# A change to a kernel

A Trainium2 kernel in raw Bass. Each change is traced through the code before it is run; then its result is given, and at the end why.

## The inputs

From the reference program:

~~~python
D_MODEL = 1024
BATCH = 1
SEQ = 512
DEPTH = 2
GRID_W = 64
CTX_LEN = 256
HEAD_DIM = 64
A_HEADS = 8
A_KV_HEADS = 2
C_HEADS = 8
C_KV_HEADS = 2
WINDOW = 128
BLOCK = 128
BRANCH_WIDTH = A_HEADS * HEAD_DIM
B_WIDTH = BRANCH_WIDTH
CONV_W = 3
N_BRANCH = 3
N_MOD = 6
ROPE_THETA = 10000.0
PEER_HEADS = 8
N_KEYS = 128
N_EXPERTS = N_KEYS * N_KEYS
PEER_TOPK = 16
PEER_QDIM = 256
PEER_BLOCK = 128
IN_COLS = (A_HEADS + 2 * A_KV_HEADS + C_HEADS + 2 * C_KV_HEADS) * HEAD_DIM + 3 * B_WIDTH + N_BRANCH * D_MODEL
DEEPNORM_ALPHA = (2 * DEPTH) ** 0.25
DEEPNORM_BETA = (8 * DEPTH) ** -0.25
LN_EPS = 1e-6
RMS_EPS = 1e-6
NEG_INF = -1e30
ATTN_SCALE = HEAD_DIM ** -0.5
kernel_name = 'hybrid_dit_gqa_conv_swa_peer'
_drawn_inputs = setup_inputs
def setup_inputs(seed: int = 0) -> dict:
    key = jax.random.key(seed)
    ks = jax.random.split(key, 21)
    L = DEPTH
    D = D_MODEL
    def nrm(k, shape, scale):
        return jax.random.normal(k, shape, jnp.float32) * scale
    return {
        'x': nrm(ks[0], (BATCH, SEQ, D), 1.0),
        'c': nrm(ks[1], (BATCH, D), 1.0),
        'ctx': nrm(ks[2], (BATCH, CTX_LEN, D), 1.0),
        'c_ctx': nrm(ks[3], (D,), 1.0),
        'w_mod': nrm(ks[4], (L, D, N_MOD * D), 0.5 * D ** -0.5),
        'b_mod': nrm(ks[5], (L, N_MOD * D), 0.02),
        'w_in': nrm(ks[6], (L, D, IN_COLS), D ** -0.5),
        'q_norm': 1.0 + nrm(ks[7], (L, HEAD_DIM), 0.02),
        'k_norm': 1.0 + nrm(ks[8], (L, HEAD_DIM), 0.02),
        'conv_w': nrm(ks[9], (L, CONV_W, B_WIDTH), CONV_W ** -0.5),
        'sink': nrm(ks[10], (L, C_HEADS), 0.5),
        'w_branch': nrm(ks[11], (L, N_BRANCH, BRANCH_WIDTH, D), DEEPNORM_BETA * BRANCH_WIDTH ** -0.5),
        'w_out': nrm(ks[12], (L, D, D), DEEPNORM_BETA * D ** -0.5),
        'ln1_g': 1.0 + nrm(ks[13], (L, D), 0.02),
        'ln1_b': nrm(ks[14], (L, D), 0.02),
        'w_pq': nrm(ks[15], (L, D, PEER_HEADS * PEER_QDIM), D ** -0.5),
        'sub_keys': nrm(ks[16], (L, PEER_HEADS, 2, N_KEYS, PEER_QDIM // 2), (PEER_QDIM // 2) ** -0.5),
        'u_tab': nrm(ks[17], (L, N_EXPERTS, D), D ** -0.5),
        'v_tab': nrm(ks[18], (L, N_EXPERTS, D), DEEPNORM_BETA * PEER_HEADS ** -0.5),
        'ln2_g': 1.0 + nrm(ks[19], (L, D), 0.02),
        'ln2_b': nrm(ks[20], (L, D), 0.02),
    }
def setup_inputs(seed=0):
    import zlib
    import numpy as np
    out = dict(_drawn_inputs(seed))
    spreads = {}
    factors = {'ctx': 8.0, 'c_ctx': 7.128, 'b_mod': 7.952, 'q_norm': 8.0, 'k_norm': 8.0, 'sink': 64.0}
    for name, (base, spread) in spreads.items():
        noise = np.random.default_rng([zlib.crc32(name.encode()), seed]).standard_normal(out[name].shape)
        drawn = base * np.exp(spread * noise) if base else spread * noise
        out[name] = __import__('jax').numpy.asarray(drawn.astype(out[name].dtype))
    for name, factor in factors.items():
        out[name] = (out[name] * factor).astype(out[name].dtype)
    return out
~~~

## The kernel

This version passes the check below. Parts that the changes do not touch are left out, as marked.

~~~python
from contextlib import ExitStack
import concourse.bass as bass
from concourse import mybir
P = 128
D = 1024
KD = D // P
LAYERS = 2
LAT, CTX = 4, 2
TILES = LAT + CTX
TOK = TILES * P
HD = 64
HEADS = 8
KV = 2
BW = HEADS * HD
BC = BW // P
SCALE = HD ** -0.5
ALPHA = (2 * LAYERS) ** 0.25
EPS = 1e-6
NEG = -1e30
LOWEST = -3.4e38
PH = 8
TOPK = 16
NK = 128
EXPERTS = NK * NK
PAIR = 2 * TOPK
UR, VR = 6, 8
NS = 3
LEAD = 3
LAG = 2
BEHIND = 36
EARLY = 12
ORDER = [(0, 4), (0, 5), (0, 0), (0, 1), (0, 2), (0, 3), (1, 0), (1, 1), (1, 2), (1, 3)]
FIRST = (0, TILES)
COUNT = (TILES, LAT)
KEYS = [(0, (4, 5)), (0, (2, 3)), (0, (0, 1)), (1, (4, 5)), (1, (0, 1)), (1, (2,)), (1, (3,))]
LATE = 6
FOLDED = (0, 6)
QUERIES = [(0, 4, False), (0, 0, False), (0, 2, True), (1, 0, False), (1, 2, True)]
CONVS = [(0, 4, 2, 256, 0), (0, 0, 2, 258, 0), (0, 2, 0, 258, 2), (1, 0, 2, 258, 0), (1, 2, 0, 258, 2)]
EDGES = {("xt", 1, 0): 1, ("xt", 2, 1): 2, ("qx", 2): 3, ("xt", 4, 1): 4, ("xt", 5, 0): 5, ("qx", 4): 6}
EDGES_FOR_CONV = (0, 1, 3, 5, 6)
BRANCHES = (1, 2, 0)
GROUP_CHUNKS = ((0, 1, 2, 3, 4, 5), (0, 1, 2, 3, 4, 5), (0, 1, 2, 3)) * 2 + ((4, 5), (4, 5))
OPENING = (0, 3, 2, 5, 1, 4)
SPLIT = 6
SH1, SC1, G1, SH2, SC2, G2 = range(6)
MODS = 12
BY_PRODUCT = (0, 1, 2, 3) + tuple(range(MODS + 4, 2 * MODS))
BLOCKS = [(0, b) for b in range(16, 48)] + [(1, b) for b in range(16)]
GROUPS_BY_DOT = len(BLOCKS) // 4
ASKED_TOGETHER = ((4, 5), (8, 9))
ENDED_TOGETHER = ((4, 5), (8, 9))
TEAMS = ((0,), (1,), (2, 3), (4, 5), (6, 7), (8, 9))
F32 = mybir.dt.float32
U32 = mybir.dt.uint32
ALU = mybir.AluOpType
ACT = mybir.ActivationFunctionType
AX = mybir.AxisListType.X
T_G1, T_L1G, T_L1B, T_G2, T_L2G, T_L2B, NROWS = 0, 2, 3, 4, 6, 7, 8
E_G2, E_L2G, E_L2B = range(3)
ROWS = ((E_G2, T_G2 + 1, 0), (E_L2G, T_L2G, 0), (E_L2B, T_L2B, 0), (E_G2, T_G2, 0),
        (E_G2, T_G2, 1), (E_L2G, T_L2G, 1), (E_L2B, T_L2B, 1))
def rows_for_end(n):
    return 3 if n < 2 else 4 if n < 6 else 7
def asks(n):
    return all(n != second for _, second in ASKED_TOGETHER)
def asked_with(n):
    return next((second for first, second in ASKED_TOGETHER if first == n), None)
def queries_asked(j):
    return sum(PH for n in range(j // PH) if asks(n)) + (j % PH if asks(j // PH) else 0)
def ended_with(m):
    return next((pair for pair in ENDED_TOGETHER if m in pair), (m,))
def team_of(m):
    g = next(g for g, tiles in enumerate(TEAMS) if m in tiles)
    return g, TEAMS[g].index(m)
def keys_job(j):
    tiles = KEYS[j][1]
    return ([[("xt", j, i)] for i in range(len(tiles))] + [[("kvp", j, part)] for part in range(4)] + [[("kvv", j)]]
            + [[("kvr", j, i)] for i in range(len(tiles))] + [[("kvt", j)]])
def queries_job(j):
    return ([[("qx", j)]] + [[("qp", j, 0, part)] for part in range(4)] + [[("qs", j), ("qp", j, 1, 0)]]
            + [[("qr", j, 0, 0), ("qp", j, 1, 1)], [("qr", j, 0, 1), ("qp", j, 1, 2)], [("qp", j, 1, 3)], [("qt", j, 0)]]
            + [[("qr", j, 1, 0)], [("qr", j, 1, 1)], [("qt", j, 1)]])
def conv_job(j):
    return [[("cv", j, st)] for st in range(16)]
def attention(pairs):
    out = [[] for _ in range(4 * len(pairs) + 3)]
    for i, (m, q) in enumerate(pairs):
        out[4 * i].append(("sc", m, q))
        for off, kind in ((0, "va"), (2, "yc")):
            if i:
                out[4 * i + off].append((kind,) + pairs[i - 1])
        for off, kind in ((1, "mx"), (2, "ex"), (3, "rs"), (3, "tp"), (3, "ev")):
            out[4 * i + off].append((kind, m, q))
    out[-3].append(("va",) + pairs[-1])
    out[-1].append(("yc",) + pairs[-1])
    return out
def near_part(*tiles):
    return attention([(m, q) for m in tiles for q in range(4)])
def attention_alone(m):
    order = ("sc4 sc5 mx4 ex4 mx5 rs4 tp4 ev4 ex5 sc6 rs5 tp5 ev5 va4 mx6 yc4 sc7 ex6 va5 mx7 yc5 rs6 tp6 ev6 ex7 "
             "va6 rs7 yc6 tp7 ev7 va7 yc7").split()
    return [[(s[:2], m, int(s[2:]))] for s in order]
def merge_first(g):
    out = []
    tiles = TEAMS[g]
    for e in range(6):
        for part in GROUP_CHUNKS[e]:
            out.append([("gp", g, e, part)])
            if e % 3 and part == 1:
                out[-1] += [("ml", m, e - 1) for m in tiles]
            if part == 4:
                out[-1] += [("sg", m, e) for m in tiles]
        if e % 3 == 2:
            out[-1] += [("sg", m, e) for m in tiles]
    return out
def merge_opening():
    out = []
    for at, e in enumerate(OPENING):
        for part in GROUP_CHUNKS[e]:
            out.append([("gp", 0, e, part)])
            if at and OPENING[at - 1] % 3 < 2 and part == 1:
                out[-1].append(("ml", 0, OPENING[at - 1]))
            if part == 4:
                out[-1].append(("sg", 0, e))
        if e % 3 == 2:
            out[-1].append(("sg", 0, e))
    return out + [[("ml", 0, OPENING[-1])]]
def merge_last(m):
    out = [[("ga", m, 0, 0)], [("ga", m, 0, 1)], [("ga", m, 1, 0), ("mk", m, 0)], [("ga", m, 1, 1)],
           [("mt", m, 0), ("mk", m, 1)], [("wo", m, 0)], [("wo", m, 1)], [("mt", m, 1), ("wo", m, 2)]]
    out += [[("wo", m, 3)], [("wo", m, 4)], [("rw", m, 0), ("wo", m, 5)], [("wo", m, 6)], [("rc", m), ("wo", m, 7)]]
    return out + [[("on", m, 0)], [("rw", m, 1), ("on", m, 1)]] + [[("on", m, st)] for st in range(2, 7)]
def merge_last_of_two(a, b):
    out = [[("ga", a, 0, 0)], [("ga", a, 0, 1)], [("ga", a, 1, 0), ("mk", a, 0), ("mk", b, 0)], [("ga", a, 1, 1)],
           [("mt", a, 0), ("mt", b, 0), ("mk", a, 1), ("mk", b, 1)], [("mt", a, 1), ("mt", b, 1)], [("rw", a, 0)], [("rc", a)]]
    out += [[("wo", a, k)] for k in range(KD)]
    out += [[("on", b, 0), ("on", a, 0)], [("rw", a, 1), ("on", a, 1)]] + [[("on", a, st)] for st in range(2, 7)]
    return out + [[("on", b, st)] for st in range(1, 7)]
def opening():
    out = [[("xp", 0, 0)], [("xp", 0, 1)]] + modulations(range(4)) + [[("xt", 0, 0)], [("xt", 0, 1)]]
    cv = iter(conv_job(0))
    keys, asked = keys_job(0), queries_job(0)
    def conv(*beside):
        return next(cv) + list(beside)
    out += keys[2:6]
    out += [conv(("kvv", 0)), conv(("kvr", 0, 0)), conv(("kvr", 0, 1)), conv(), conv(), [("kvt", 0)]]
    out += asked[1:5] + [[("qs", 0), ("qp", 0, 1, 0)], [("qr", 0, 0, 0), ("qp", 0, 1, 1)], [("qr", 0, 0, 1), ("qp", 0, 1, 2)],
                         [("qp", 0, 1, 3)]]
    out += [conv(), [("qt", 0, 0)], conv(("qr", 0, 1, 0)), conv(("qr", 0, 1, 1)), [("qt", 0, 1)]] + list(cv)
    beside = merge_opening()
    near = attention([(0, q) for q in range(8)])
    for i in range(max(len(near), len(beside))):
        if i < len(beside):
            out.append(beside[i])
        if i < len(near):
            out.append(near[i])
    out += merge_last(0)
    long = [g for g in out if any(d[0] in ("kvp", "cv", "qp", "gp", "wo") for d in g)]
    for i in range(len(BLOCKS)):
        long[1 + i * (len(long) - 9) // len(BLOCKS)].append(("md", i))
    last = next(i for i, g in enumerate(out) if ("md", 31) in g)
    out[last].append(("tab", 0))
    return out
def modulations(which):
    which = list(which)
    return ([[("mod", b, 0)] + ([("mod", which[i - 1], 1)] if i else []) for i, b in enumerate(which)]
            + [[("mod", which[-1], 1)]])
def plan():
    out = []
    def alone(groups):
        for g in groups:
            out.append((None, list(g)))
    def spread_over(at, groups, lo, hi):
        for i, g in enumerate(groups):
            at.setdefault(lo + i * (hi - lo) // len(groups), []).extend(g)
    def lead(n):
        l = ORDER[n][0]
        alone([[("turn", n)]])
        for jj, st in ((0, 0), (0, 1), (0, 2), (1, 0), (0, 3), (1, 1), (1, 2), (0, 4), (2, 0), (1, 3), (2, 1), (2, 2), (1, 4)):
            alone([[("lead", l, jj, st)]])
            if (jj, st) == (0, 2):
                alone([[("hn", n)]])
    def ending(*tiles):
        far = attention([(m, q) for m in tiles for q in range(4, 8)])
        return far + (merge_last(*tiles) if len(tiles) == 1 else merge_last_of_two(*tiles))
    alone(opening())
    lead(0)
    def hosted(n):
        at = {}
        def put(groups, lo, hi):
            spread_over(at, groups, lo, hi)
        if n == 0:
            put(near_part(1) + merge_first(1) + ending(1), 0, 62)
            put(keys_job(1), 62, 74)
            put([[("turn", 1)], [("row", 0)], [("row", 1)], [("row", 2)]], 74, 78)
            put(keys_job(2) + queries_job(1) + conv_job(1), 78, 126)
        elif n == 1:
            put(near_part(2, 3) + merge_first(2) + ending(2), 0, 84)
            put([[("turn", 2)]], 84, 85)
            put(ending(3), 86, 126)
        elif n == 2:
            put(queries_job(2)[0:1], 0, 1)
            put(queries_job(2)[1:] + conv_job(2), 10, 40)
            put(near_part(4, 5), 44, 78)
            put([[("turn", 3)], [("row", 3)]], 78, 80)
            put(merge_first(3), 82, 126)
        elif n == 3:
            put(ending(4, 5), 0, 66)
            put(keys_job(3), 66, 82)
            put([[("turn", 4)], [("turn", 5)]], 82, 85)
            put(modulations(BY_PRODUCT[4:]), 84, 126)
        elif n == 4:
            put(keys_job(4) + queries_job(3), 46, 80)
            put(near_part(6), 90, 126)
        elif n == 5:
            put([[("tab", 1)]], 20, 21)
            put(keys_job(5) + conv_job(3), 42, 66)
            put(near_part(7) + merge_first(4), 70, 128)
        elif n == 6:
            put([[("nk", 0)]], 0, 1)
            put(ending(7), 1, 26)
            put(queries_job(4)[0:1], 26, 27)
            put(queries_job(4)[1:] + conv_job(4), 33, 68)
            put([[("turn", 7)], [("row", 4)], [("row", 5)], [("row", 6)]], 74, 78)
            put(near_part(8, 9) + merge_first(5)[0:16], 79, 126)
        elif n == 7:
            put(merge_first(5)[16:], 0, 28)
            put(ending(8, 9), 28, 82)
            put([[("turn", 8)], [("turn", 9)]], 82, 85)
        if n + 1 < FIRST[ORDER[n][0]] + COUNT[ORDER[n][0]]:
            put([[("hn", n + 1)]], 127, 128)
        return at
    for l in range(LAYERS):
        for S in range(P * COUNT[l] + BEHIND + 8):
            n = FIRST[l] + S // P
            at = hosted(n) if S % P == 0 and S // P < COUNT[l] else at if S % P else {}
            out.append(((l, S), at.get(S % P, [])))
        if l == 0:
            alone(keys_job(LATE) + attention_alone(SPLIT) + merge_last(SPLIT))
            lead(SPLIT)
    return out
ENDS = {"kvt": "kv", "on": "out", "turn": "turn", "hn": "hn", "row": "row", "tab": "tab", "sg": "sg", "ml": "ml", "mt": "mt",
        "ev": "ev", "yc": "yc", "mod": "mod", "qt": "q", "cv": "cv", "nk": "nk"}
LAST = {"on": 6, "mod": 1, "qt": 1, "cv": 15}
def stages_before(steps):
    count = dict.fromkeys(ENDS.values(), 0)
    out = {}
    for _, beside in steps:
        for d in beside:
            out[d] = dict(count)
            if d[0] in ENDS and (d[0] not in LAST or d[2] == LAST[d[0]]):
                count[ENDS[d[0]]] += 1
    return out
def number_among(steps):
    count, out = {}, {}
    for _, beside in steps:
        for d in beside:
            count[d[0]] = out[d] = count.get(d[0], 0) + 1
    return out
def chunk_counts(steps):
    used, n = {}, 0
    for at, beside in steps:
        if at:
            l, S = at
            i, k = divmod(S, TOPK)
            j = PH * FIRST[l] + i
            if k in (8, 9) and i + LEAD < PH * COUNT[l] and asks((j + LEAD) // PH):
                n += 1
                used["q", j + LEAD, k - 8] = n
        for d in beside:
            if d[0] == "mod" and d[2] == 0:
                n += 4
            elif d[0] in ("kvp", "qp", "gp", "ga", "wo") or d[0] == "cv" and d[2] % 4 < 3:
                n += 1
            elif d[0] == "lead" and d[3] == 0:
                n += 2
                used["q", PH * FIRST[d[1]] + d[2], 1] = n
            used[d] = n
    return used
def chunk_order(steps):
    out = []
    for at, beside in steps:
        if at:
            l, S = at
            i, k = divmod(S, TOPK)
            j = PH * FIRST[l] + i
            if k in (8, 9) and i + LEAD < PH * COUNT[l] and asks((j + LEAD) // PH):
                out.append(("q", j + LEAD, k - 8))
        for d in beside:
            if d[0] == "mod" and d[2] == 0:
                out += [("mod", d[1], part) for part in range(4)]
            elif d[0] in ("kvp", "qp", "gp", "ga", "wo"):
                out.append(d)
            elif d[0] == "cv" and d[2] % 4 < 3:
                out.append(("cv", d[1], 3 * (d[2] // 4) + d[2] % 4))
            elif d[0] == "lead" and d[3] == 0:
                out += [("q", PH * FIRST[d[1]] + d[2], part) for part in range(2)]
    return out
def couples(order):
    place, last = [], []
    opened = {}
    for n, d in enumerate(order):
        couple = d[:-1] + (d[-1] // 2,)
        if d[-1] % 2 == 0:
            opened[couple] = len(last)
            last.append(n)
        u = opened[couple]
        last[u] = n
        place.append((u, d[-1] % 2))
    return place, [n + 1 for n in last]
def slots():
    m_at, u_at, v_at, users = {}, {}, {}, {}
    turns = {"u": 0, "v": 0}
    def take(ring, size, who):
        slot = (ring, turns[ring] % size)
        turns[ring] += 1
        earlier = users.setdefault(slot, [])
        earlier.append(who)
        return slot + (len(earlier), earlier[-2] if len(earlier) > 1 else None)
    for i in range(len(BLOCKS)):
        m_at[i] = take("v", VR, ("block_dots", 2 * i + 2))
    for l in range(LAYERS):
        r0, n = P * FIRST[l], P * COUNT[l]
        for S in range(n + BEHIND):
            if S < n:
                u_at[r0 + S] = take("u", UR, ("dots_done", r0 + S + 1))
            if S >= BEHIND:
                row = r0 + S - BEHIND
                ring = "u" if S >= n and (S - n) % (UR + VR) >= VR else "v"
                v_at[row] = take(ring, UR if ring == "u" else VR, ("v_used", row + 1))
    return m_at, u_at, v_at
class Chain:
    def __init__(self, eng, sem):
        self.eng, self.sem, self.k = eng, sem, 0
    def inc(self, ins):
        ins.then_inc(self.sem, 1)
        self.k += 1
    def wait(self):
        self.eng.wait_ge(self.sem, self.k)
class Waits:
    def __init__(self, eng, sems):
        self.eng, self.sems, self.seen = eng, sems, {}
    def wait_ge(self, name, n):
        if n > self.seen.get(name, 0):
            self.eng.wait_ge(self.sems[name], n)
            self.seen[name] = n
def hybrid_dit_peer(nc, x, ctx, cc, c_rows, w_mod, w_modt, b_mod, w_qkv, q_norm, k_norm, conv_w, sink, w_conv, w_gb,
                    w_out, ln, w_pq, sub_keys, u_tab, v_tab, rope_c, rope_s, out):
    with ExitStack() as stack:
        def sb(name, shape, dt=F32):
            return stack.enter_context(nc.sbuf_tensor(name, shape, dt))
        def sem(name):
            return stack.enter_context(nc.semaphore(name))
        x_all = sb("x_all", [P, TILES, D])
        rows = sb("rows", [P, 3, D])
        cols = sb("cols", [P, LAYERS, KD, NROWS])
        wring = sb("wring", [P, NS, 2 * D])
        keys = sb("keys", [P, 2 * PH, P])
        ur = sb("ur", [P, UR, D])
        vr = sb("vr", [P, VR, D])
        hn = sb("hn", [P, D])
        hT = sb("hT", [P, KD, 2, P])
        spread = sb("spread", [P, 2, PAIR, 32])
        kT = sb("kT", [P, 2, TOK])
        vals = sb("vals", [P, 2, TILES, P])
        ident = sb("ident", [P, P])
        iota16 = sb("iota16", [P, TOPK])
        pick_mask = sb("pick_mask", [P, 8, 32])
        tri = sb("tri", [P, 2, P])
        ropec = sb("ropec", [P, LAT, HD])
        ropes = sb("ropes", [P, LAT, HD])
        qn = sb("qn", [P, LAYERS, HD])
        kn = sb("kn", [P, LAYERS, HD])
        sinks = sb("sinks", [P, LAYERS, HEADS])
        nsink = sb("nsink", [P, LAYERS, HEADS])
        convw = sb("convw", [P, LAYERS, BC, 3])
        ccol = sb("ccol", [P, KD, 2])
        csig = sb("csig", [P, KD, 2])
        csilu = sb("csilu", [P, KD, 32])
        bias_t = sb("bias_t", [P, LAYERS, 48])
        mod_t = sb("mod_t", [P, LAYERS, 48, 2])
        ln_t = sb("ln_t", [P, 4 * LAYERS, KD])
        msb = sb("msb", [P, 2, P])
        kss = sb("kss", [P, 2, KV])
        qss = sb("qss", [P, 2, HEADS])
        mx = sb("mx", [P, 2, 2, 2])
        nm = sb("nm", [P, 2, 2])
        sums = sb("sums", [P, 2, 3, 2])
        total = sb("total", [P, 2, 2])
        rec = sb("rec", [P, 2, 2])
        fold = sb("fold", [P, 3, 2, KD])
        stats = sb("stats", [P, 2, 2, 6])
        mv = sb("mv", [P, 2, 2])
        sd_m = sb("sd_m", [P, 3])
        sd_e = sb("sd_e", [P, 3])
        q_kept = x_all[:, LAT:TILES, :].rearrange("p t (h q) -> p (t h) q", q=2 * P)
        qT_sb = sb("qT_sb", [P, 2, P])
        sc = [sb(f"sc{b}", [P, 2, P]) for b in range(2)]
        work = sb("work", [P, 2, TOPK * TOPK])
        cand = work[:, 0, :].rearrange("p (a b) -> p a b", b=TOPK)
        cand2 = work[:, 1, :].rearrange("p (a b) -> p a b", b=TOPK)
        sc2 = work[:, 1, :].rearrange("p (a b) -> p a b", b=P)
        eq = work[:].rearrange("p t (a b) -> p (t a) b", b=TOPK)
        gates = sb("gates", [P, PH * TOPK])
        v16 = sb("v16", [P, 2, TOPK])
        i16 = sb("i16", [P, 2, TOPK], U32)
        i16f = sb("i16f", [P, 2, TOPK])
        top = sb("top", [P, TOPK])
        pos = sb("pos", [P, TOPK], U32)
        ab = sb("ab", [P, 2, TOPK], U32)
        abf = sb("abf", [P, 2, TOPK])
        sel = sb("sel", [P, 2, TOPK])
        ntop = sb("ntop", [P, 1])
        te = sb("te", [P, TOPK])
        tsum = sb("tsum", [P, 2])
        idx = sb("idx", [P, PH * TOPK], U32)
        idxf = sb("idxf", [P, 2, PAIR])
        idxT = sb("idxT", [P, 3, PAIR], U32)
        dots = sb("dots", [P, 2, TOPK])
        gl = sb("gl", [P, TOPK])
        coef = sb("coef", [P, 2, PAIR])
        q_all = sb("q_all", [P, 2, 2, BC, P])
        edges = sb("edges", [P, KD, 2])
        AK = 36.25
        arena = sb("arena", [P, int(AK * 256)])
        def region(kb, *shape):
            n = 1
            for v in shape:
                n *= v
            a0 = int(kb * 256)
            assert a0 + n <= AK * 256, (kb, shape)
            v = arena[:, a0:a0 + n]
            if len(shape) == 2:
                return v.rearrange("p (a b) -> p a b", b=shape[1])
            if len(shape) == 3:
                return v.rearrange("p (a b c) -> p a b c", b=shape[1], c=shape[2])
            return v
# ... lines 439 to 458 left out
        def first(lo, *shape):
            n = 1
            for v in shape:
                n *= v
            v = spare[:, lo:lo + n]
            return v.rearrange("p (a b) -> p a b", b=shape[1]) if len(shape) == 2 else v
# ... lines 465 to 470 left out
        def gate_sums(m):
            return mrow0 if m == 0 else mrow[team_of(m)[1]]
        def far_gates(m):
            return sga0 if m == 0 else sga[team_of(m)[1]]
        def gate_of(m, e):
            return (sg if m else sg0)[place_of(m, e)]
        def sums_turned(m):
            return mT[place_ended(m)] if m else mT0
        def side(m):
            return ORDER[m][1] % 2
        def turned_of(m, k):
            return xTg[:, k, 2 + side(m) * P:2 + (side(m) + 1) * P]
        def conv_of(m):
            return yb_all[:, side(m)]
        def far_of(m):
            return yfar0 if m == 0 else yfar[place_ended(m)]
        def asked_of(m, q):
            return q_all[:, 0 if q >= 4 else 1, side(m)]
        def conv_buffers(j):
            return (xbs, zb, ycv) if j else (xbs0, zb0, ycv0)
        def place_ended(m):
            return ended_with(m).index(m)
        def far_bank(m, hf):
            if m in FOLDED:
                return (5, 3)[hf]
            return 5 + 2 * hf if len(ended_with(m)) == 1 else 4 + 2 * hf + place_ended(m)
        def turned_bank(m, hf):
            return 4 + hf if len(ended_with(m)) == 1 else 4 + 2 * hf + place_ended(m)
        def out_bank(m):
            return 6 if len(ended_with(m)) == 1 else 4 + 2 * place_ended(m)
        def merge_bank(m, e):
            return 2 * place_of(m, e) + (4 if m else 0)
# ... lines 503 to 506 left out
        ps = stack.enter_context(nc.psum_tensor("ps", [P, 8 * BW], F32))
        def bank(b, lo=0, hi=BW):
            return ps[:, b * BW + lo:b * BW + hi]
        def near_scores(b, lo, hi):
            return ps[:, b * BW:(b + 4) * BW].rearrange("p (h n) -> p h n", h=2)[:, :, lo:hi]
        def far_scores(b):
            return bank(b + 1).rearrange("p (h n) -> p h n", h=2)
        xts = nc.dram_tensor("xts", [LAYERS, TILES, P, KD, P], F32).ap()
        def row_of(t):
            return t.partition_broadcast(P)
# ... lines 517 to 529 left out
        PLAN = plan()
        M_AT, U_AT, V_AT = slots()
        def held(at):
            ring, k, n, _ = at
            return (ur[:, k, :], u_in[k], 16 * n) if ring == "u" else (vr[:, k, :], v_in[k], 16 * n)
        USED = chunk_counts(PLAN)
        CHUNKS, COUPLE_READ = couples(chunk_order(PLAN))
        DONE = number_among(PLAN)
        BEFORE = stages_before(PLAN)
        READ = {m: n + 1 for n, m in enumerate(d[1] for _, beside in PLAN for d in beside if d[0] == "on" and d[2] == 0)}
        XT_BEFORE = [sum(len(tiles) for _, tiles in KEYS[:j]) for j in range(len(KEYS) + 1)]
        def by_scalar(n):
            return n - int(n > 1)
        def bias_bank(m):
            return 0 if m in FOLDED else 4
        def job_of(l, t):
            return (next(j for j, (ll, tiles) in enumerate(KEYS) if ll == l and t in tiles),
                    next(j for j, (ll, t0, _) in enumerate(QUERIES) if ll == l and t0 <= t < t0 + 2),
                    next(j for j, c in enumerate(CONVS) if c[0] == l and c[1] <= t < c[1] + 2))
        def kept(j):
            return KEYS[j] in ((0, (2, 3)), (1, (2,)), (1, (3,)))
        def columns(j, i):
            if j == LATE:
                return xTl
            if KEYS[j] == (0, (2, 3)):
                return xT_aside[i]
            if KEYS[j] == (1, (2,)):
                return xT_aside[1]
            return xTg[:, :, 2 + i * P:2 + (i + 1) * P]
        def asked_before(j, br):
            l, t0, _ = QUERIES[j - 1]
            return max(DONE["sc", m, q] for m in (ORDER.index((l, t0)), ORDER.index((l, t0 + 1)))
                       for q in (range(4) if br else range(4, 8)))
        def convolved_read(j):
            l, t0 = CONVS[j - 1][:2]
            teams = {team_of(ORDER.index((l, t)))[0] for t in (t0, t0 + 1)}
            return max(USED["gp", g, e, 5] for g in teams for e in (0, 3))
        def pair_of(m, q):
            return (1 if q < 4 else 0), q % 4, (q % 2 if m == SPLIT and q >= 4 else 0)
        def buffers_of(m, q):
            return 0 if q < 4 or m == 0 else 1 + pair_of(m, q)[2]
        def spread_sums(m, q):
            return over_sum[0 if q < 4 or m == 0 else 1]
        def number(m, q):
            return DONE["sc", m, q] - 1
        def mod_number(b):
            return BY_PRODUCT.index(b)
        def turned_before(a):
            return sum(2 if ORDER[d[1]][1] < LAT else 1 for d in DONE if d[0] == "sc" and DONE[d] <= a)
        def two_at_a_time(m, q):
            return m == SPLIT and q > 4
        def place_of(m, e):
            g, i = team_of(m)
            return i if len(TEAMS[g]) > 1 else groups_of(m).index(e) % 2
        def groups_of(m):
            return OPENING if m == 0 else tuple(range(6))
        def gates_before(m, e):
            at = groups_of(m).index(e)
            return next((b for b in groups_of(m)[:at][::-1] if place_of(m, b) == place_of(m, e)), None)
        def group_before(m, e):
            at = groups_of(m).index(e)
            return next((b for b in groups_of(m)[:at][::-1] if b % 3 != 2 and place_of(m, b) == place_of(m, e)), None)
        def keys_of(m, branch):
            l, t = ORDER[m]
            context = list(range(LAT, TILES))
            if t >= LAT:
                return context, []
            if branch == 0:
                return list(range(LAT)), context
            return list(range(max(t - 1, 0), min(t + 1, LAT - 1) + 1)), context
# ... lines 600 to 604 left out
            def load(src):
                c = ring[0]
                ring[0] += 1
                if c >= NS:
                    w.wait_ge("w_used", COUPLE_READ[c - NS])
                sp.dma_start(wring[:, c % NS, :], src).then_inc(w_in[c % NS], 16)
            def wpq_couple(j):
                n, h = divmod(j, PH)
                load(w_pq[ORDER[n][0], h])
# ... lines 614 to 714 left out
            def gather_u(row):
                j, k = divmod(row, TOPK)
                w.wait_ge("idx_done", j + 1)
                before = U_AT[row][3]
                if before:
                    w.wait_ge(*before)
                at = j % PH * TOPK + k
                u, landed, _ = held(U_AT[row])
                nc.gpsimd.indirect_dma_start(
                    u, None, u_rows, bass.IndirectOffsetOnAxis(ap=idx[:, at:at + 1], axis=0)
                ).then_inc(landed, 16)
            def gather_v(row):
                pair, at = divmod(row, PAIR)
                w.wait_ge("it_done", pair + 1)
                before = V_AT[row][3]
                if before:
                    w.wait_ge(*before)
                i = 8 * (at % 4) + at // 4
                v, landed, _ = held(V_AT[row])
                nc.gpsimd.indirect_dma_start(
                    v, None, v_rows, bass.IndirectOffsetOnAxis(ap=idxT[:, pair % 3, i:i + 1], axis=0)
                ).then_inc(landed, 16)
# ... lines 737 to 751 left out
            def chunk():
                c, half = CHUNKS[ring[0]]
                ring[0] += 1
                pe.wait_ge(w_in[c % NS], 16 * (c // NS + 1))
                return wring[:, c % NS, half * D:(half + 1) * D]
            def mm(o, lhsT, rhs, first=True, last=True):
                return nc.tensor.matmul(o, lhsT, rhs, start=first, stop=last, skip_group_check=True)
            def turn(o, src):
                return nc.tensor.transpose(o, src, ident[:])
# ... lines 761 to 797 left out
            def to_all(b, l, r):
                w.wait_ge("cols_done", l + 1)
                for k in range(KD):
                    m = mm(bank(b + k // 4, k % 4 * P, (k % 4 + 1) * P), cols[:, l, k, r:r + 1].to_broadcast([P, P]), ident[:])
                return m
            def row(r):
                _, at, l = ROWS[r]
                free_banks(("row", r))
                to_all(4 + 2 * (r % 2), l, at).then_inc(s["row_mm"], 1)
            def mixer_rows(m, part):
                l, t = ORDER[m]
                if part == 0:
                    w.wait_ge("mT_done", DONE["mt", ended_with(m)[-1], 1])
                    k = to_all(4, l, T_G1 + int(t >= LAT))
                else:
                    w.wait_ge("y_read", max(READ[k] for k in ended_with(m)))
                    to_all(6, l, T_L1G)
                    k = to_all(bias_bank(m), l, T_L1B)
                k.then_inc(s["rb_mm"], 1)
# ... lines 817 to 850 left out
            def turn_near_keys():
                free_banks(("nk", 0))
                w.wait_ge("nk_roped", 1)
                turn(bank(4, 0, P), near_k).then_inc(s["nk_mm"], 1)
            def keys_product(j, part):
                if j == LATE:
                    return late_keys_product(part)
                w.wait_ge("xT_done", by_scalar(XT_BEFORE[j + 1]))
                if j == 0:
                    w.wait_ge("xT_dve", 1)
                src = chunk().rearrange("p (a b) -> p a b", b=BW)
                for i in range(len(KEYS[j][1])):
                    for a in range(2):
                        k = 2 * part + a
                        m = mm(bank(6 + i), columns(j, i)[:, k, :], src[:, a, :], k == 0, k == KD - 1)
                m.then_inc(s["w_used"], 1)
            def turn_keys(j):
                w.wait_ge("rk_done", XT_BEFORE[j + 1])
                w.wait_ge("v_copied", j + 1)
                if j == LATE:
                    turn(bank(4, 0, P), rkl[:, 0:P]).then_inc(s["tk_mm"], 1)
                    return
                for i in range(len(KEYS[j][1])):
                    for br in range(2):
                        m = turn(bank(4, (2 * br + i) * P, (2 * br + i + 1) * P), rk[:, i, br * P:(br + 1) * P])
                m.then_inc(s["tk_mm"], 1)
            def queries_product(j, br, part):
                l, t0, again = QUERIES[j]
                if br == part == 0:
                    free_banks(("qp", j, 0, 0))
                    if again:
                        w.wait_ge("x_re", 32 * (1 + l))
                src = chunk().rearrange("p (a b) -> p a b", b=BW)
                for i in range(2):
                    for a in range(2):
                        k = 2 * part + a
                        m = mm(bank(4 + 2 * br + i), xTg[:, k, 2 + i * P:2 + (i + 1) * P], src[:, a, :], k == 0, k == KD - 1)
                m.then_inc(s["w_used"], 1)
            def turn_queries(j, br):
                w.wait_ge("rqc_done" if br else "rqa_done", 2 * j + 2)
                for i in range(2):
                    for k in range(BC):
                        m = turn(bank(4 + 2 * br + i, k * P, (k + 1) * P), rq[:, i, k * P:(k + 1) * P])
                m.then_inc(s["tqc_mm" if br else "tqa_mm"], 1)
# ... lines 895 to 934 left out
                def close(half):
                    return mm(bank(b + 2 * half, 0, P * len(near)), asked_of(m, q)[halves[half], c, :],
                              kT[halves[half], br, near[0] * P:(near[-1] + 1) * P])
                def context(half):
                    return mm(bank(b + 1, half * 2 * P, (half + 1) * 2 * P), asked_of(m, q)[halves[half], c, :],
                              kT[halves[half], br, LAT * P:TOK])
# ... lines 941 to 1026 left out
            def turn_m(m, hf):
                w.wait_ge("m_done", DONE["mk", m, hf])
                for k in range(4):
                    x_ = turn(bank(turned_bank(m, hf), k * P, (k + 1) * P), gate_sums(m)[:, (4 * hf + k) * P:(4 * hf + k + 1) * P])
                x_.then_inc(s["mt_mm"], 1)
# ... lines 1032 to 1057 left out
            def turn_back(n):
                free_banks(("hn", n))
                w.wait_ge("hT_done", n + 1)
                w.wait_ge("hT_dve", sum(m <= n for m in FOLDED))
                for k in range(KD):
                    m = turn(bank(4 + k // 4, k % 4 * P, (k % 4 + 1) * P), hT[:, k, int(not asks(n)), :])
                m.then_inc(s["hn_mm"], 1)
# ... lines 1065 to 1077 left out
            def key_scores(j):
                n, h = divmod(j, PH)
                w.wait_ge("keys_in", 16 * (ORDER[n][0] + 1))
                w.wait_ge("qT_copied", queries_asked(j if asks(n) else j - PH) + 1)
                w.wait_ge("sc_copied", j)
                for k in range(2):
                    q = qT_sb[:, k, :] if asks(n) else q_kept[:, h, k * P:(k + 1) * P]
                    m = mm(bank(3, k * P, (k + 1) * P), q, keys[:, 2 * h + k, :])
                m.then_inc(s["sc_mm"], 1)
            def by_picks(o, src, name):
                for c in range(4):
                    m = mm(bank(3, o, o + PAIR)[32 * c:32 * c + 32, :], src,
                           ident[:].rearrange("p (i c) -> p c i", c=4)[:, c, :])
                m.then_inc(s[name], 1)
# ... lines 1092 to 1189 left out
            def flat(v):
                return v.rearrange("p a b -> p (a b)")
            act.wait_ge(s["c_in"], 32)
            nc.scalar.activation(csig[:], ccol[:], ACT.Sigmoid).then_inc(s["c_sig"], 1)
            def mod(b, st):
                l, e = divmod(b, MODS)
                if st == 0:
                    w.wait_ge("w_used", USED["mod", b, 0])
                    w.wait_ge("mod_tr", mod_number(b) - 1)
                    nc.scalar.copy(msb[:, e % 2, :], bank(4 * l + e % 2, 0, P)).then_inc(s["mod_copied"], 1)
                elif b == 1:
                    w.wait_ge("rows_in", 16)
                    nc.scalar.activation(c_sig_rows, c_silu_rows, ACT.Sigmoid).then_inc(s["sig_made"], 1)
            def row(r):
                place, _, l = ROWS[r]
                b = 4 + 2 * (r % 2)
                w.wait_ge("md_done", GROUPS_BY_DOT)
                if r >= 3:
                    w.wait_ge("f_read" if place == E_G2 else "x_new", 2 if l == 0 else FIRST[1])
                w.wait_ge("row_mm", r + 1)
                nc.scalar.copy(rows[:, place, :], ps[:, b * BW:(b + 2) * BW]).then_inc(s["row_done"], 1)
            def modulate(o, b, l, kind, shift, scale):
                for k in range(KD):
                    m = nc.scalar.activation(o[:, k, :], bank(b + k // 4, k % 4 * P, (k % 4 + 1) * P), ACT.Identity,
                                             scale=mod_t[:, l, KD * scale + k, kind:kind + 1],
                                             bias=mod_t[:, l, KD * shift + k, kind:kind + 1])
                return m
            def modulate_folded(o, b, which):
                w.wait_ge("fold_done", which + 1)
                for k in range(KD // 2):
                    m = nc.scalar.activation(o[:, k, :], bank(b, k * P, (k + 1) * P), ACT.Identity,
                                             scale=fold[:, which, 0, k:k + 1], bias=fold[:, which, 1, k:k + 1])
                return m
# ... lines 1223 to 1245 left out
            def edge_back(j):
                w.wait_ge("x_mid", BEFORE["qx", j]["out"])
                w.wait_ge("edge_done", EDGES["qx", j] - 1)
                nc.scalar.copy(xTg[:, :, 0:2], edges[:]).then_inc(s["edge_done"], 1)
# ... lines 1250 to 1266 left out
            def near_keys_out():
                t = KEYS[LATE][1][0]
                w.wait_ge("nk_mm", 1)
                nc.scalar.copy(kT[:, 1, t * P:(t + 1) * P], bank(4, 0, P)).then_inc(s["nk_done"], 1)
            def keys_out(j):
                tiles = KEYS[j][1]
                n = len(tiles) * P
                w.wait_ge("tk_mm", j + 1)
                if j == LATE:
                    nc.scalar.copy(kT[:, 0, tiles[0] * P:tiles[0] * P + P], bank(4, 0, P)).then_inc(s["kT_done"], 1)
                    return
                nc.scalar.copy(kT[:, :, tiles[0] * P:tiles[0] * P + n], bank(4).rearrange("p (a b) -> p a b", b=2 * P)[:, :, 0:n]
                               ).then_inc(s["kT_done"], 1)
            def query_roots(j):
                w.wait_ge("qsq_done", j + 1)
                nc.scalar.activation(qss[:], qss[:], ACT.Sqrt).then_inc(s["qsd_done"], 1)
            def queries_out(j, br):
                w.wait_ge("tqc_mm" if br else "tqa_mm", j + 1)
                if j:
                    w.wait_ge("s_mm", asked_before(j, br))
                nc.scalar.copy(q_all[:, br].rearrange("p i k n -> p (i k n)"), ps[:, (4 + 2 * br) * BW:(6 + 2 * br) * BW]
                               ).then_inc(s["qTc_done" if br else "qTa_done"], 1)
            def conv(j, st):
                l, t0, _, n, _ = CONVS[j]
                c, u = divmod(st, 4)
                e = 4 * j + c
                if u == 0:
                    w.wait_ge("w_used", USED["cv", j, st])
                    w.wait_ge("zb_done", e)
                    if j == 0:
                        w.wait_ge("rows_made", 1)
                    nc.scalar.copy(conv_buffers(j)[0][:, 0:n], bank(4 if j else 0, 0, n)).then_inc(s["xbs_done"], 1)
# ... lines 1299 to 1348 left out
            def gate(m, e):
                g = team_of(m)[0]
                w.wait_ge("w_used", USED["gp", g, e, 3])
                if e % 3 == 2:
                    o = far_gates(m)[:, e // 3 * BW:(e // 3 + 1) * BW]
                else:
                    o = gate_of(m, e)
                    if group_before(m, e) is not None:
                        w.wait_ge("m_evac", DONE["ml", m, group_before(m, e)])
                nc.scalar.activation(o, bank(merge_bank(m, e)), ACT.Sigmoid).then_inc(s["sg_done"], 1)
            def turned_m(m, hf):
                w.wait_ge("mt_mm", DONE["mt", m, hf])
                nc.scalar.copy(flat(sums_turned(m)[:, 4 * hf:4 * hf + 4, :]), bank(turned_bank(m, hf))).then_inc(s["mT_done"], 1)
            def gate_row(m):
                w.wait_ge("rb_mm", DONE["rw", m, 0])
                w.wait_ge("mt_mm", DONE["mt", m, 1])
                nc.scalar.copy(gate_sums(m), ps[:, 4 * BW:6 * BW]).then_inc(s["g1_copied"], 1)
            def out_root(m):
                w.wait_ge("var_m", m + 1)
                nc.scalar.activation(sd_m[:, 1:2], sd_m[:, 0:1], ACT.Sqrt).then_inc(s["std_m"], 1)
# ... lines 1369 to 1383 left out
            def copy_qT(j):
                n, h = divmod(j, PH)
                w.wait_ge("w_used", USED["q", j, 1])
                w.wait_ge("sc_mm", j)
                got = bank(2).rearrange("p (a b) -> p a b", b=2 * P)
                m = nc.scalar.copy(qT_sb[:], got[:, :, 0:P])
                second = asked_with(n)
                if second is not None:
                    w.wait_ge("sc_mm", max(PH * (s_ + 1) for _, s_ in ((0, -1),) + ASKED_TOGETHER if s_ < n))
                    m = nc.scalar.copy(q_kept[:, h, :].rearrange("p (a b) -> p a b", b=P), got[:, :, P:2 * P])
                m.then_inc(s["qT_copied"], 1)
            def copy_scores(j):
                w.wait_ge("sc_mm", j + 1)
                w.wait_ge("top_done", j - 1)
                nc.scalar.copy(flat(sc[j % 2]), bank(3, 0, 2 * P)).then_inc(s["sc_copied"], 1)
            def exp_top(j):
                w.wait_ge("top_done", j + 1)
                nc.scalar.activation(te[:], top[:], ACT.Exp, bias=ntop[:], accum_out=tsum[:, 0:1]).then_inc(s["exp_done"], 1)
            def gelu(j):
                w.wait_ge("dots_done", TOPK * (j + 1))
                w.wait_ge("coef_done", j)
                nc.scalar.activation(gl[:], dots[:, j % 2, :], ACT.Gelu).then_inc(s["gelu_done"], 1)
# ... lines 1406 to 1420 left out
            def lead(l, jj, st):
                j = PH * FIRST[l] + jj
                if st == 1:
                    copy_qT(j)
                elif st == 2:
                    copy_scores(j)
                elif st == 3:
                    exp_top(j)
# ... lines 1429 to 1481 left out
            def over(a, n):
                return a.rearrange("p (h o) -> p h o", o=1).to_broadcast([P, a.shape[1], n])
            def of_all(a, n):
                return a.rearrange("p (o f) -> p o f", o=1).to_broadcast([P, n, a.shape[1]])
# ... lines 1486 to 1501 left out
            def silu_rows():
                dve.wait_ge(s["sig_made"], 1)
                v.tensor_tensor(c_silu_rows, c_silu_rows, c_sig_rows, ALU.mult).then_inc(s["rows_made"], 1)
                w.wait_ge("rows_made", 1)
# ... lines 1506 to 1526 left out
            def fold_tables(which):
                l, g, ll, kind, sh, sc = ((0, T_L1G, 0, 1, SH2, SC2), (0, T_L2G, 1, 0, SH1, SC1), (1, T_L1G, 1, 0, SH2, SC2))[which]
                w.wait_ge("cols_done", max(l, ll if which == 2 else 0) + 1)
                w.wait_ge("md_done", GROUPS_BY_DOT if ll else 8)
                scale = mod_t[:, ll, KD * sc:KD * (sc + 1), kind]
                ch.inc(v.tensor_tensor(fold[:, which, 0, :], cols[:, l, :, g], scale, ALU.mult))
                ch.inc(v.tensor_tensor(fold[:, which, 1, :], cols[:, l, :, g + 1], scale, ALU.mult))
                ch.wait()
                v.tensor_tensor(fold[:, which, 1, :], fold[:, which, 1, :], mod_t[:, ll, KD * sh:KD * (sh + 1), kind], ALU.add
                                ).then_inc(s["fold_done"], 1)
            def modulate_folded(o, b, which):
                w.wait_ge("fold_done", which + 1)
                for k in range(KD // 2, KD):
                    m = v.tensor_scalar(o[:, k, :], bank(b + 1, (k - 4) * P, (k - 3) * P), fold[:, which, 0, k:k + 1],
                                        fold[:, which, 1, k:k + 1], ALU.mult, ALU.add)
                return m
            def turned(j, i):
                w.wait_ge("tx_mm", 2)
                w.wait_ge("mod_done", 4)
                o = columns(0, 1)
                for k in range(KD):
                    m = v.tensor_scalar(o[:, k, :], bank(6 + k // 4, k % 4 * P, (k % 4 + 1) * P), mod_t[:, 0, KD * SC1 + k, 1:2],
                                        mod_t[:, 0, KD * SH1 + k, 1:2], ALU.mult, ALU.add)
                m.then_inc(s["xT_dve"], 1)
            def near_keys_ready():
                w.wait_ge("near_copied", 1)
                rope(near_k, near_k, KEYS[LATE][1][0], KV, near_tmp).then_inc(s["nk_roped"], 1)
            def norm(o, q, n, rstd, g):
                q3 = q.rearrange("p (h f) -> p h f", f=HD)
                ch.inc(v.tensor_tensor(q3, q3, over(rstd, HD), ALU.mult))
                ch.wait()
                ch.inc(v.tensor_tensor(o.rearrange("p (h f) -> p h f", f=HD), q3, of_all(g, n), ALU.mult))
                ch.wait()
# ... lines 1560 to 1699 left out
            def reciprocals(m, q):
                a = number(m, q)
                br, _, _ = pair_of(m, q)
                w.wait_ge("p_done", 3 * a + 3)
                w.wait_ge("rt_mm", a - 1)
                parts = 1 + (ORDER[m][1] < LAT) + br
                if parts > 1:
                    ch.inc(v.tensor_reduce(total[:, a % 2, :], sums[:, a % 2, 0:parts, :].rearrange("p k h -> p h k"), AX, ALU.add))
                    ch.wait()
                v.reciprocal(rec[:, a % 2, :], total[:, a % 2, :] if parts > 1 else sums[:, a % 2, 0, :]
                             ).then_inc(s["rec_done"], 1)
            def attended(m, q):
                a = number(m, q)
                br, c, at = pair_of(m, q)
                w.wait_ge("rt_copied", a + 1)
                w.wait_ge("pv_mm", a + 1)
                o = ynear[team_of(m)[1]] if br else far_of(m)
                v.tensor_tensor(o[:, c, :], bank(7 - 4 * at, 0, P), spread_sums(m, q)[:, a % 2, :], ALU.mult
                                ).then_inc(s["yT_done"], 1)
            def make_table(l):
                if l:
                    w.wait_ge("mod_done", len(BY_PRODUCT))
                else:
                    w.wait_ge("md_done", 8)
                for r, what in ((T_G1, G1), (T_G2, G2)):
                    ch.inc(v.tensor_copy(cols[:, l, :, r:r + 2], mod_t[:, l, KD * what:KD * (what + 1), :]))
                ch.inc(v.tensor_copy(cols[:, l, :, T_L1G:T_L1B + 1], ln_t[:, 4 * l:4 * l + 2, :].rearrange("p w k -> p k w")))
                v.tensor_copy(cols[:, l, :, T_L2G:T_L2B + 1], ln_t[:, 4 * l + 2:4 * l + 4, :].rearrange("p w k -> p k w")
                              ).then_inc(s["cols_done"], 1)
# ... lines 1729 to 1736 left out
                    v.tensor_tensor(o, gate, product, ALU.mult).then_inc(s["m_evac"], 1)
# ... lines 1738 to 1740 left out
                    v.tensor_tensor(o, o, gate, ALU.add).then_inc(s["m_evac"], 1)
                w.wait_ge("m_evac", DONE["ml", m, e])
            def merged_far(m, hf):
                o = gate_sums(m)[:, hf * BW:(hf + 1) * BW]
                kept_gates = far_gates(m)[:, hf * BW:(hf + 1) * BW]
                w.wait_ge("sg_done", DONE["sg", m, 5])
                w.wait_ge("w_used", USED["ga", ended_with(m)[0], hf, 1])
                ch.wait()
                ch.inc(v.tensor_tensor(kept_gates, kept_gates, bank(far_bank(m, hf)), ALU.mult))
                ch.wait()
                v.tensor_tensor(o, o, kept_gates, ALU.add).then_inc(s["m_done"], 1)
                w.wait_ge("m_done", DONE["mk", m, hf])
# ... lines 1753 to 1787 left out
            def norm_stats(xt, of):
                ch.wait()
                for half in range(2):
                    ch.inc(v.bn_stats(stats[:, of, half, :], xt[:, half * BW:(half + 1) * BW]))
            def norm_var(sd, name, of):
                ch.wait()
                ch.inc(v.bn_aggr(mv[:, of, :], stats[:, of].rearrange("p a b -> p (a b)")))
                ch.wait()
                v.tensor_scalar(sd[:, 0:1], mv[:, of, 1:2], 1.0, EPS, ALU.mult, ALU.add).then_inc(s[name], 1)
            def norm_apply(sd, xt, of):
                ch.inc(v.reciprocal(sd[:, 2:3], sd[:, 1:2]))
                ch.wait()
                return v.tensor_scalar(xt, xt, mv[:, of, 0:1], sd[:, 2:3], ALU.subtract, ALU.mult)
            def tile_begins(n):
                w.wait_ge("hn_mm", n + 1)
                w.wait_ge("dots_done", P * n)
                v.tensor_copy(hn[:], ps[:, 4 * BW:6 * BW]).then_inc(s["hn_done"], 1)
                w.wait_ge("hn_done", n + 1)
            def dot(row):
                j, k = divmod(row, TOPK)
                u, landed, n16 = held(U_AT[row])
                dve.wait_ge(landed, n16)
                w.wait_ge("gelu_done", j - 1)
                v.tensor_tensor_reduce(u, u, hn[:], 1.0, 0.0, ALU.mult, ALU.add,
                                       dots[:, j % 2, k:k + 1]).then_inc(s["dots_done"], 1)
            def coefficients(j):
                at = j % PH * TOPK
                w.wait_ge("gelu_done", j + 1)
                w.wait_ge("gate_done", j + 1)
                w.wait_ge("ct_mm", j // 2 - 1)
                v.tensor_tensor(coef[:, j // 2 % 2, j % 2 * TOPK:(j % 2 + 1) * TOPK], gl[:], gates[:, at:at + TOPK], ALU.mult
                                ).then_inc(s["coef_done"], 1)
# ... lines 1820 to 1896 left out
            def turn_picks(pair):
                w.wait_ge("it_mm", pair + 1)
                w.wait_ge("v_used", PAIR * (pair - 2))
                v.tensor_scalar(idxT[:, pair % 3, :], bank(3, 2 * P, 2 * P + PAIR), float(ORDER[pair // 4][0] * EXPERTS), None,
                                ALU.add).then_inc(s["it_done"], 1)
            def spread_pair(pair):
                w.wait_ge("ct_mm", pair + 1)
                w.wait_ge("v_used", PAIR * (pair - 1))
                c4 = bank(3, 2 * P + PAIR, 2 * P + 2 * PAIR)
                o = spread[:, pair % 2].rearrange("p i n -> p (i n)").rearrange("p (i n) -> p i n", n=32)
                for g in range(4):
                    x_ = v.tensor_tensor(o[:, 8 * g:8 * g + 8, :], over(c4[:, 8 * g:8 * g + 8], 32), pick_mask[:], ALU.mult)
                    if g < 3:
                        ch.inc(x_)
                x_.then_inc(s["spread_done"], 1)
# ... lines 1912 to 1963 left out
            def lead(l, jj, st):
                j = PH * FIRST[l] + jj
                if st == 3:
                    for k in range(10):
                        route_step(j, k)
                elif st == 4:
                    for k in range(10, TOPK):
                        route_step(j, k)
# ... lines 1972 to 2015 left out
def _rope_tables():
    import numpy as np
    quarter = HD // 4
    row = np.repeat(np.arange(LAT * P // 64), 64)
    col = np.tile(np.arange(64), LAT * P // 64)
    inv = np.power(np.float32(10000.0), -np.arange(quarter, dtype=np.float32) / np.float32(quarter)).astype(np.float32)
    ang = (np.stack([row, col], -1).astype(np.float32)[..., None] * inv).astype(np.float32)
    c, s = np.cos(ang), np.sin(ang)
    cos = np.stack([c, c], 2)
    sin = np.stack([-s, s], 2)
    place = lambda a: np.ascontiguousarray(a.reshape(LAT, P, HD).transpose(1, 0, 2))
    return place(cos), place(sin)
def kernel(x, c, ctx, c_ctx, w_mod, b_mod, w_in, q_norm, k_norm, conv_w, sink, w_branch, w_out, ln1_g, ln1_b,
# ... lines 2029 to 2031 left out
    def coupled(w):
        return w.reshape(w.shape[:-3] + (w.shape[-3] // 2, 2, P, D)).swapaxes(-3, -2).reshape(w.shape[:-3] + (w.shape[-3] // 2, P, 2 * D))
    from concourse.bass_utils import run_bass_kernel_spmd
    a = {n: np.asarray(v) for n, v in dict(x=x, ctx=ctx, q_norm=q_norm, k_norm=k_norm, u_tab=u_tab, v_tab=v_tab).items()}
    L = LAYERS
# ... lines 2037 to 2068 left out
    for n, v in a.items():
        arrays[f"in_{n}"] = np.ascontiguousarray(v)
        aps[n] = nc.dram_tensor(f"in_{n}", v.shape, mybir.dt.from_np(v.dtype), kind="ExternalInput").ap()
    out = nc.dram_tensor("out_0", (1, LAT * P, D), F32, kind="ExternalOutput").ap()
# ... lines 2073 to 2076 left out
~~~

## The check

Each version is built for the chip and then run in the instruction-level simulator with its race detector on. The run must end, and the outputs must be finite and agree with the reference within bounds. A version can fail by a data race, a semaphore race, a deadlock, NaN or inf, wrong values, a read of memory that it has not written, or a refusal by the build. The simulator fills memory that was never written with NaN and refuses most reads of bytes that still belong to an earlier tile.

## Change 1, to the kernel above

~~~diff
--- before.py
+++ after.py
@@ -219,14 +219,15 @@
             put(near_part(7) + merge_first(4), 70, 128)
         elif n == 6:
             put([[("nk", 0)]], 0, 1)
-            put(ending(7), 1, 26)
-            put(queries_job(4)[0:1], 26, 27)
-            put(queries_job(4)[1:] + conv_job(4), 33, 68)
+            put(ending(7), 26, 54)
+            put(queries_job(4)[0:1], 54, 55)
+            put(queries_job(4)[1:], 59, 74)
             put([[("turn", 7)], [("row", 4)], [("row", 5)], [("row", 6)]], 74, 78)
-            put(near_part(8, 9) + merge_first(5)[0:16], 79, 126)
+            put(conv_job(4), 78, 96)
+            put(near_part(8, 9) + merge_first(5)[0:10], 96, 126)
         elif n == 7:
-            put(merge_first(5)[16:], 0, 28)
-            put(ending(8, 9), 28, 82)
+            put(merge_first(5)[10:], 0, 32)
+            put(ending(8, 9), 32, 82)
             put([[("turn", 8)], [("turn", 9)]], 82, 85)
         if n + 1 < FIRST[ORDER[n][0]] + COUNT[ORDER[n][0]]:
             put([[("hn", n + 1)]], 127, 128)
~~~

### Trace

1. Hunk by hunk, all inside `hosted(n)`.
- n=6: `ending(7)` moves from [1,26) to [26,54). It touches far scores, q_all[:,0], bank 7, and the ga, wo and on stages.
- n=6: `queries_job(4)[0:1]` moves from 26 to 54, and `[1:]` goes to [59,74). They touch xTg, q_all and banks 4 to 7.
- n=6: `conv_job(4)` is separated and moves to [78,96), after turn 7 and rows 4 to 6. It touches xTg and the conv buffers.
- n=6: `near_part(8, 9) + merge_first(5)[0:10]` goes to [96,126). Previously the cut was at 16.
- n=7: `merge_first(5)[10:]` goes to [0,32), and `ending(8,9)` to [32,82).
USED, DONE, BEFORE and CHUNKS are recomputed from the plan, so every count taken from them follows the new order.

2. Could moving `ending(7)` break its order against the queries? `queries_out` waits `w.wait_ge("s_mm", asked_before(j, br))`. For j=4, br=0 this is the larger DONE of ("sc",6,q) and ("sc",7,q), q=4..7. All of those stay before `qt` in the plan: ending(7) has its last group before 54, and `qt` comes after 59. The overwrite of q_all[:,0] therefore follows its last reader. Closed by that wait.

3. Do turn 7 and the rows still follow their producers? ending(7), with `on` stage 6 last, finishes by 53, and turn 7 is at 74. hn 7 is at 127. Rows 4 to 6 wait `f_read` or `x_new` at FIRST[1]=6, which are reached by the trailing rows of tile 5, about 44 steps into tile 6. Row 74 lies beyond that. No cycle shows.

4. Does the conv still precede its readers? conv_job(4) has 16 groups over [78,96), the last at 78+15*18//16 = 94. It reads the xTg written by qx at 54. The branch product that needs it is part 4 of e=0, later than 96. The order is kept.

5. Can the weight ring block? `load` c waits for the couple c-3 to be fully read. A hosted couple's two halves lie a few steps apart, except the one across the cut. merge_first(5) has 6,6,4,6,6,4 groups, so [0:10] is e=0 parts 0..5 and e=1 parts 0..3. The cut falls between the couples (2,3) and (4,5), not inside one. Peer couples are read at k=8 and k=9, adjacent. At no point do three further couples open inside an open one. The ring closes.

6. The place of the cut itself. Near part 8,9 has 4*8+3 = 35 groups, and with 10 more that makes 45 over [96,126). Group i is at 96+i*30//45. Group 35 (e=0 part 0) is at 119, group 41 (e=1 part 0) at 123, and group 44 (e=1 part 3) at 96+29 = 125. The old cut at 16 ended on e=2 part 3, whose list also gets both `sg` entries by `if e % 3 == 2: out[-1] += ...`, so no gate was left in PSUM. Now the list ends with e=1 part 3, and `if part == 4: out[-1] += [("sg", m, e) ...]` puts sg(8,1) and sg(9,1) with part 4, the first group of tile 7, at 0.

7. Does anything use those banks between 125 of tile 6 and 0 of tile 7? `merge_bank(m, e)` is `2 * place_of(m, e) + 4`. Team (8,9) gives place 0 for m=8 and 1 for m=9, hence banks 4 and 6. `gate` reads `bank(merge_bank(m, e))`, so bank 4 holds the finished gate product of m=8, e=1 after part 3. At 127, `put([[("hn", n + 1)]], 127, 128)` puts ("hn",7) (7 < 10, so it is issued). `turn_back(7)` executes `turn(bank(4 + k // 4, ...), hT...)` for k=0..7, filling banks 4 and 5 entirely. The pending gate product in bank 4 is overwritten.

8. Could `free_banks(("hn", 7))` hold the transposes back? Its body is left out. BEFORE is built by `stages_before`, which counts only entries earlier in the plan, and ("sg",8,1) comes after ("hn",7). A wait formed from BEFORE does not include that sigmoid. The other printed waits in `turn_back` are `hT_done` and `hT_dve`, neither of which the e=1 sigmoid raises. So TensorE may write bank 4 before or while ScalarE reads it.

9. Is ScalarE ordered from its side? `gate(8,1)` waits `w_used` at USED["gp",5,1,3], which is reached at 125, before the transposes. It waits on no `hn_mm`. Its other wait is `m_evac` for ml(8,0), which rides with e=1 part 1. ScalarE's read of bank 4 and TensorE's transposes thus have no order either way in the printed lines. The Trainium skill's PSUM page states that two engines in the same bank and quadrant at once is a collision, with wrong data.

10. There is a second reader too: `tile_begins(7)` on VectorE does `v.tensor_copy(hn[:], ps[:, 4 * BW:6 * BW])` after `hn_mm` 8. Nothing printed orders it with the sigmoid of m=8 in bank 4. Reads by two engines in one bank and quadrant also collide by that page. Part 4 of e=1 follows in the same team's banks. Its product bank lies in left-out `merge` lines, so nothing is claimed there.

11. If the sigmoid happened to run late enough, it would give a gate made from the turned h of tile 7, finite but wrong, and image tile (1,2) would differ. That is the consequence on a lucky schedule. The missing order itself is what the race detector meets first.

12. Remaining place: `ending(8, 9)` over [32,82) still follows merge_first(5)[10:], 22 groups over [0,32), the last at 21*32//22 = 30. It keeps its order.

13. Weighing: queries, conv, rows and the ring close. The cut at 10 leaves a live gate product in bank 4 across hn 7, with its sigmoid behind the overwrite and no wait between ScalarE's read and TensorE's write. The forecast is a data race on PSUM bank 4, with wrong values behind it.

Verdict before the run: it fails with a data race (chance of passing: 4 in 100).

### Result

The version failed with a data race.

~~~text
PsumBankConflict: PSUM bank conflict (core 0): Activation READ(ps) and the earlier PE WRITE(ps) both use PSUM bank 4, partitions 0-31, and nothing orders them: the earlier instruction is PE instruction #7050 and engine Activation is only synchronized with PE instructions through #7038.
Prior Instruction I-20652 :  PE Matmult out=[dt.float32@ps_set+2432:[[4096, 128], [1, 128]]] in=[dt.float32@ident_set:[[128, 128], [1, 128]], dt.float32@hT_set+768:[[2048, 128], [1, 128]]] start_tensor_calc=True stop_tensor_calc=True is_transpose=True tile_size=(128, 128) tile_position=(0, 0) 
Current Instruction I-25056 : ACT Activation wait:S[m_evac]>=33 out=[dt.float32@arena_set+8768:[[9280, 128], [1, 512]]] in=[dt.float32@ps_set+2048:[[4096, 128], [1, 512]], 0, 1, 0] func=ActivationFunctionType.Sigmoid  update:S[sg_done]++1
~~~

## Trying a fix

Steps 6 to 9 found this: the write at ps_set+2432 is the k=3 transpose of ("hn",7), and the read of 512 at ps_set+2048 is sg(8,1) in bank 4. A repair must end tile 6's share where no gate product is pending: at 16.

~~~diff
--- before.py
+++ after.py
@@ -225,7 +225,7 @@
             put([[("turn", 7)], [("row", 4)], [("row", 5)], [("row", 6)]], 74, 78)
             put(conv_job(4), 78, 96)
-            put(near_part(8, 9) + merge_first(5)[0:10], 96, 126)
+            put(near_part(8, 9) + merge_first(5)[0:16], 96, 126)
         elif n == 7:
-            put(merge_first(5)[10:], 0, 32)
+            put(merge_first(5)[16:], 0, 32)
             put(ending(8, 9), 32, 82)
             put([[("turn", 8)], [("turn", 9)]], 82, 85)
~~~

The list before ("hn",7) now ends with e=2 part 3, which carries both sigmoids, after the ml of e=1 at part 1; banks 4 and 5 hold nothing pending. The 51 groups fill steps 96 to 125, at most two a step, so only one merge couple opens between the peer halves at 120 and 121, and the ring holds. The risk left is a fault of the moved conv or ending that the first one hid, in lines left out. Chance of passing: 85 in 100.

The patched version passed the check.

The run confirms that with the cut at 16 the moved stages pass together, and the patched version was not run on a chip. The patch cures the fault: the `sg` entries of e=1, among them the one that raced, and those of e=2 now precede `("hn", 7)`, so a wait counted from `BEFORE` can include them. That `free_banks` does wait for them rests on lines left out and on the passing run. The try's "must" is too strict: by the printed lists, a cut at 0 would leave no gate product pending either. It gives up the cut at 10 and keeps the moved ranges. The run does not prove the moves of `ending(7)`, the queries and `conv_job(4)` one by one. No other printed place needs mending.

## Why change 1 failed

The deciding rule is that two engines which use one PSUM bank and quadrant need an order between them. It comes from the message and the Trainium skill's PSUM page.

Before the change these lines were protected by the cut at 16: each gate product of `merge_first(5)` that was finished in tile 6 had its sigmoid before hn 7.

A chip could be harmed: by that page, reads that collide mostly get wrong data, and a late sigmoid would read the turned h in place of the gate sums (not run).

The trace in hindsight. Steps 6 to 9 decided it. Recounts of 119, 123, 125, 94, 30 and the 22 groups hold.

Step 3 is false where it says the counts are "reached by the trailing rows of tile 5, about 44 steps into tile 6". Those `BEHIND + 8` = 44 extra steps belong to layer 0's own loop, which ends before tile 6's steps begin. Its conclusion stands. Step 5 speaks of a couple "across the cut", but there is none: as the same step then counts, the cut falls between couples, so its conclusion stands too.

Step 8 rested on the left-out `free_banks`; the message settles that nothing ordered this sigmoid with the transposes. Step 10's second reader, `tile_begins(7)`, is not named by the message; the patched version lacks that exposure, since no gate product is pending across hn 7.

To carry over. When a hosted job list is cut or moved around a stage that reuses fixed PSUM banks, list which products in those banks are unfinished or unread at the cut, and check that the stage waits for their last readers. Where its waits are counted from the plan, those readers must come before it there, since such a count includes only entries earlier in the plan; a place in the plan alone does not order two engines.
